# A change to a kernel

A Trainium2 kernel in Tile for eight cores. Each change is traced through the code before it is run; then its result is given, and at the end why.

## The inputs

From the reference program:

~~~python
D_MODEL = 2048
BATCH = 1
SEQ = 512
DEPTH = 1
HG_HEADS = 8
HG_HEAD_DIM = 128
HG_WIDTH = HG_HEADS * HG_HEAD_DIM
ML_HEADS = 4
ML_QK_DIM = 128
ML_V_DIM = 256
ML_QK_WIDTH = ML_HEADS * ML_QK_DIM
ML_V_WIDTH = ML_HEADS * ML_V_DIM
ML_CONV = 4
CHUNK = 64
D_FF = 5632
FFN_CONV = 3
EPS = 1e-6
SPLIT_SIZES = (HG_WIDTH, HG_WIDTH, HG_WIDTH, HG_WIDTH, 2 * ML_QK_WIDTH, ML_V_WIDTH, ML_V_WIDTH, ML_HEADS, ML_HEADS, D_MODEL, D_MODEL)
IN_WIDTH = sum(SPLIT_SIZES)
FG_OFFSET = sum(SPLIT_SIZES[:8])
kernel_name = "hybrid_hgrn2_mlstm_convffn_block"
_drawn_inputs = setup_float32
def setup_float32(seed: int = 0) -> dict:
    key = jax.random.key(0)
    ks = jax.random.split(key, 24)
    f32 = jnp.float32
    def nrm(k, shape, scale):
        return jax.random.normal(k, shape, f32) * scale
    def gains(k, shape):
        return 1.0 + nrm(k, shape, 0.05)
    b_in = nrm(ks[6], (DEPTH, IN_WIDTH), 0.02)
    b_in = b_in.at[:, FG_OFFSET:FG_OFFSET + ML_HEADS].add(jnp.linspace(3.0, 6.0, ML_HEADS, dtype=f32))
    return {
        "x": nrm(ks[0], (BATCH, SEQ, D_MODEL), 1.0),
        "norm_mix_pre": gains(ks[1], (DEPTH, D_MODEL)),
        "norm_mix_post": gains(ks[2], (DEPTH, D_MODEL)),
        "norm_ffn_pre": gains(ks[3], (DEPTH, D_MODEL)),
        "norm_ffn_post": gains(ks[4], (DEPTH, D_MODEL)),
        "w_in": nrm(ks[5], (DEPTH, D_MODEL, IN_WIDTH), D_MODEL ** -0.5),
        "b_in": b_in,
        "hg_lb_logits": nrm(ks[7], (DEPTH + 1, HG_WIDTH), 0.1),
        "hg_norm": gains(ks[8], (DEPTH, HG_WIDTH)),
        "ml_conv_w": nrm(ks[9], (DEPTH, ML_CONV, 2 * ML_QK_WIDTH), ML_CONV ** -0.5),
        "ml_conv_b": nrm(ks[10], (DEPTH, 2 * ML_QK_WIDTH), 0.02),
        "ml_norm": gains(ks[11], (DEPTH, ML_V_WIDTH)),
        "w_up_a": nrm(ks[12], (DEPTH, HG_WIDTH, D_MODEL), HG_WIDTH ** -0.5),
        "w_up_b": nrm(ks[13], (DEPTH, ML_V_WIDTH, D_MODEL), ML_V_WIDTH ** -0.5),
        "w_out": nrm(ks[14], (DEPTH, D_MODEL, D_MODEL), D_MODEL ** -0.5),
        "ffn_w_gate": nrm(ks[15], (DEPTH, D_MODEL, D_FF), D_MODEL ** -0.5),
        "ffn_w_up": nrm(ks[16], (DEPTH, D_MODEL, D_FF), D_MODEL ** -0.5),
        "ffn_conv_w": nrm(ks[17], (DEPTH, FFN_CONV, D_FF), FFN_CONV ** -0.5),
        "ffn_conv_b": nrm(ks[18], (DEPTH, D_FF), 0.02),
        "ffn_w_down": nrm(ks[19], (DEPTH, D_FF, D_MODEL), D_FF ** -0.5),
    }
def setup_float32(seed=0):
    import zlib
    import numpy as np
    out = dict(_drawn_inputs(seed))
    spreads = {}
    factors = {'hg_lb_logits': 6.629, 'ml_conv_b': 6.63, 'ffn_conv_b': 4.901}
    for name, (base, spread) in spreads.items():
        noise = np.random.default_rng([zlib.crc32(name.encode()), seed]).standard_normal(out[name].shape)
        drawn = base * np.exp(spread * noise) if base else spread * noise
        out[name] = __import__('jax').numpy.asarray(drawn.astype(out[name].dtype))
    for name, factor in factors.items():
        out[name] = (out[name] * factor).astype(out[name].dtype)
    return out
def setup_inputs():
    return {k: jnp.asarray(v).astype(jnp.bfloat16) for k, v in setup_float32(0).items()}
~~~

## The kernel

This version passes the check below.

~~~python
import numpy as np
from concourse import bass, mybir
BF = mybir.dt.bfloat16
F32 = mybir.dt.float32
ALU = mybir.AluOpType
ACT = mybir.ActivationFunctionType
AX = mybir.AxisListType
ALL = ("core_a", "core_b", "hbm")
EPS = 1e-6
D = 2048
T = 512
H = 256
K1 = 1024
def input_shard_spec():
    return {
        "norm_mix_post": (None, ALL),
        "norm_ffn_pre": (None, ALL),
        "norm_ffn_post": (None, ALL),
        "hg_lb_logits": (None, ALL),
        "hg_norm": (None, ALL),
        "ml_norm": (None, ALL),
        "w_up_a": (None, None, ALL),
        "w_up_b": (None, None, ALL),
        "w_out": (None, None, ALL),
        "ffn_w_gate": (None, None, ALL),
        "ffn_w_up": (None, None, ALL),
        "ffn_conv_w": (None, None, ALL),
        "ffn_conv_b": (None, ALL),
        "ffn_w_down": (None, None, ALL),
    }
def _tables():
    i = np.arange(128)
    le = (i[:, None] <= i[None, :])
    maskbig = np.where(le, 0.0, 1e4)
    hgmask = (le & (i[:, None] // 64 == i[None, :] // 64)).astype(np.float64)
    sel = np.zeros((8, 16))
    for r in range(8):
        sel[r, 0:8] = (np.arange(8) // 2 == r // 2)
        sel[r, 8:12] = (np.arange(4) == r // 2)
        sel[r, 12:16] = (np.arange(4) == r // 2)
    big = np.concatenate([le.astype(np.float64), maskbig, hgmask], axis=1)
    return np.eye(128, dtype=np.float32), big.astype(np.float32), sel.astype(np.float32)
def kernel(tc, ins, outs):
    nc = tc.nc
    V, S, PE, G, SP = nc.vector, nc.scalar, nc.tensor, nc.gpsimd, nc.sync
    out = outs[0]
    id_np, big_np, sel_np = _tables()
    id_d = nc.inline_tensor(id_np, name="tab_id")
    big_d = nc.inline_tensor(big_np, name="tab_big")
    sel_d = nc.inline_tensor(sel_np, name="tab_sel")
    x_d = ins["x"][0]
    win = ins["w_in"][0].rearrange("(k p) n -> p k n", p=128)
    bin_ = ins["b_in"][0]
    GROUPS = [list(range(8))]
    with (
        tc.sbuf_pool(name="P", bufs=1) as P,
        tc.sbuf_pool(name="C", bufs=1) as C,
        tc.psum_pool(name="ps", bufs=4) as PS,
        tc.manual_schedule(),
    ):
        def at(off_k, shape, dt, name):
            return P.tile(shape, dt, name=name, offset=int(off_k * K1))
        def region(lo, hi):
            pos = [lo * K1]
            def alloc(shape, dt, name):
                n = int(np.prod(shape[1:])) * (4 if dt == F32 else 2)
                t = P.tile(shape, dt, name=name, offset=int(pos[0]))
                pos[0] += -(-n // 32) * 32
                assert pos[0] <= hi * K1, name
                return t
            return alloc
        xt = [at(4 * j, [128, D], BF, f"x{j}") for j in range(4)]
        Wiv = at(16, [128, 16, 264], BF, "Wiv")
        Wqk = at(24.5, [128, 16, 128], BF, "Wqk")
        Wf = at(28.5, [128, 16, 128], BF, "Wf")
        Wq = at(32.5, [128, 16, 128], BF, "Wq")
        Wga = at(40, [128, 16, 256], BF, "Wga")
        Wog = at(48, [128, 16, 256], BF, "Wog")
        Wgb = at(56, [128, 16, 256], BF, "Wgb")
        hT = at(64, [128, 16, T], BF, "hT")
        qkrec = at(80, [128, 8, T], BF, "qkrec")
        Wfu = at(88.5, [128, 16, 640], BF, "Wfu")
        yrec = at(111, [128, 8, 2, T], BF, "yrec")
        Wua = at(127, [128, 8, 256], BF, "Wua")
        Wub = at(131, [128, 8, 256], BF, "Wub")
        mrec = at(135, [128, 8, 2, T], BF, "mrec")
        u_a = at(160, [128, 8, 2, H], BF, "u_a")
        junk = at(152, [128, D], BF, "junk")
        xo = at(108.5, [128, 4, 256], BF, "xo")
        sgf = at(152, [128, T], F32, "sgf")
        kk = at(154, [128, T], F32, "kk")
        expb = at(168, [128, T], F32, "expb")
        Mbc = at(170, [128, T], F32, "Mbc")
        Dt = at(172, [128, 4, 128], F32, "Dt")
        hn = at(174, [128, 4, 128], F32, "hn")
        bcum = at(170, [128, T], F32, "bcum")
        expn = at(158, [128, T], F32, "expn")
        RX = region(0, 16)
        RU = region(176, 190.6)
        RV = region(36.5, 40)
        ident_f = C.tile([128, 128], F32, name="ident_f")
        big = C.tile([128, 384], F32, name="big")
        tri, maskbig = big[:, 0:128], big[:, 128:256]
        ident = C.tile([128, 128], BF, name="ident")
        ones_bf = C.tile([128, 128], BF, name="ones_bf")
        hgmask = C.tile([128, 128], mybir.dt.uint16, name="hgmask")
        ones_f = C.tile([128, 128], F32, name="ones_f")
        mhalf = C.tile([128, 8], F32, name="mhalf")
        epsc = C.tile([128, 1], F32, name="epsc")
        sel = C.tile([128, 16], F32, name="sel")
        prow1 = C.tile([38, 128], BF, name="prow1")
        prowf = at(172, [4, 704], BF, "prowf")
        pf = C.tile([128, 80], F32, name="pf")
        bivb = C.tile([128, 520], BF, name="bivb")
        g3b = C.tile([128, 256], BF, name="g3b")
        ld = lambda dst, src: SP.dma_start(out=dst, in_=src)
        ld(xt[0][:], x_d[0:128, :])
        ld(xt[1][:], x_d[128:256, :])
        b1 = ins["b_in"][0:1, :]
        pid = SP.partition_id()
        head = pid // 2
        qkoff = (pid // 2) * 128 + (pid % 2) * 512
        paced = []
        def big_ld(dst, src, depth=2):
            i = SP.dma_start(out=dst, in_=src)
            if len(paced) >= depth:
                tc.add_manual_dep(i.ins, paced[-depth].ins.name,
                                  mybir.DependencyInfo(mybir.DependencyClass.Sync, mybir.DependencyReason.DATA))
            paced.append(i)
        wcol = lambda dst, off, n: big_ld(dst, win[:, :, bass.ds(off, n)])
        kview = lambda n, lo, hi: ins[n][0].rearrange("(k p) n -> p k n", p=128)[:, :, lo:hi]
        S.dma_start(out=ident_f[:], in_=id_d[:, :])
        S.dma_start(out=prow1[0:16, :], in_=ins["norm_mix_pre"][0].rearrange("(k p) -> k p", p=128))
        wcol(Wga[:], pid * 256 + 7176, 256)
        ld(xt[2][:], x_d[256:384, :])
        ld(xt[3][:], x_d[384:512, :])
        bg = bin_[7176:11272].rearrange("(m r p) -> m r p", m=2, p=128)
        for m in range(2):
            ld(prow1[22 + 2 * m:24 + 2 * m, :], bg[m, bass.ds(pid * 2, 2), :])
        ld(prow1[20:21, :], b1[:, bass.ds(qkoff + 4096, 128)])
        ld(prow1[21:22, :], ins["ml_conv_b"][0:1, bass.ds(qkoff, 128)])
        ld(prow1[26:30, :], ins["ml_conv_w"][0][:, bass.ds(qkoff, 128)])
        b4 = bin_[0:4096].rearrange("(m h p) -> m h p", m=4, p=128)
        ld(prow1[16:20, :], b4[:, bass.ds(pid, 1), :].rearrange("m o p -> m (o p)"))
        wcol(Wqk[:], qkoff + 4096, 128)
        ld(prow1[30:32, :], ins["hg_lb_logits"][:, :])
        ld(prow1[32:33, :], ins["hg_norm"][:, :])
        ld(prow1[33:34, :], ins["ml_norm"][:, :])
        ld(prow1[34:36, :], ins["norm_mix_post"][0].rearrange("(b p) -> b p", p=128))
        ld(prow1[36:38, :], ins["norm_ffn_pre"][0].rearrange("(b p) -> b p", p=128))
        wcol(Wf[:], pid * 128 + 1024, 128)
        ld(prowf[0:3, :], ins["ffn_conv_w"][0])
        ld(prowf[3:4, :], ins["ffn_conv_b"][0:1, :])
        ld(bivb[:, 0:128], b1[:, bass.ds(pid * 128 + 2048, 128)].broadcast_to([128, 128]))
        wcol(Wiv[:, :, 0:128], pid * 128 + 2048, 128)
        ld(bivb[:, 128:256], b1[:, bass.ds(pid * 128 + 5120, 128)].broadcast_to([128, 128]))
        ld(bivb[:, 256:264], b1[:, 7168:7176].broadcast_to([128, 8]))
        ld(Wiv[:, :, 256:264], win[:, :, 7168:7176])
        wcol(Wiv[:, :, 128:256], pid * 128 + 5120, 128)
        wcol(Wq[:], pid * 128, 128)
        ld(sel[:], sel_d[bass.ds(pid, 1), :].broadcast_to([128, 16]))
        ld(big[:], big_d[:, :])
        wcol(Wog[:, :, 0:128], pid * 128 + 6144, 128)
        ld(bivb[:, 264:392], b1[:, bass.ds(pid * 128 + 6144, 128)].broadcast_to([128, 128]))
        ld(bivb[:, 392:520], b1[:, bass.ds(pid * 128 + 3072, 128)].broadcast_to([128, 128]))
        wcol(Wog[:, :, 128:256], pid * 128 + 3072, 128)
        ld(xo[:], x_d.rearrange("(j p) d -> p j d", p=128)[:, :, bass.ds(pid * 256, 256)])
        ld(g3b[:], ins["norm_ffn_post"][0:1, :].broadcast_to([128, 256]))
        V.memset(ones_bf[:], 1.0)
        V.memset(ones_f[:], 1.0)
        V.memset(mhalf[:], -0.5)
        V.memset(epsc[:], EPS)
        V.tensor_copy(ident[:], ident_f[:])
        def rsq(dst, src, n, scale):
            V.tensor_scalar(dst, src, scale, EPS, ALU.mult, ALU.add)
            G.tensor_tensor(out=dst, in0=dst, in1=mhalf[:, 0:n], op=ALU.pow)
        nsem = [0]
        def send(cc, dst, src):
            sem = cc.sems[nsem[0]]
            nsem[0] += 1
            inc = cc.remote_dma_broadcast_einops(dst, src, remote_sem=sem, repeat="R p f -> S p R f")
            cc.wait_inc(sem, inc, acquire=[dst])
        hsl = [slice(0, H), slice(H, T)]
        ssr = [C.tile([128, 8, 2], F32, name=f"ssr{i}") for i in range(2)]
        strec = [C.tile([128, 8, 6], F32, name=f"strec{i}") for i in range(2)]
        hqb = C.tile([128, 1], F32, name="hqb")
        ssx = C.tile([128, 4], F32, name="ssx")
        sga = C.tile([128, 2, T], BF, name="sga")
        sgb = C.tile([128, 2, T], BF, name="sgb")
        xoT = C.tile([128, 2, T], BF, name="xoT")
        uu = [u_a, None]
        W1 = region(0, 16)
        def mm16(p, W, c0, n0, n1, k0=0, k1=16):
            for k in range(k0, k1):
                PE.matmul(p[:], W[:, k, c0:c0 + 128], hT[:, k, n0:n1], start=(k == 0), stop=(k == 15))
        def proj(W, c0, n0, n1, tag="mm"):
            p = PS.tile([128, n1 - n0], F32, name="pp", tag=tag)
            mm16(p, W, c0, n0, n1)
            return p
        def gate_half(W, dst, col, hh, blocks):
            for b in blocks:
                p = proj(W, b * 128, hh * H, (hh + 1) * H)
                S.activation(dst[:, b, hsl[hh]], p[:], ACT.Sigmoid, bias=pf[:, col + b:col + b + 1])
        qab = {}
        def up_part(hh, b):
            sl = hsl[hh]
            qa = PS.tile([128, H], F32, name="qa", tag="mm")
            for r in range(8):
                PE.matmul(qa[:], Wua[:, r, b * 128:(b + 1) * 128], yrec[:, r, 0, sl], start=(r == 0), stop=(r == 7))
            qb = PS.tile([128, H], F32, name="qb", tag="mm")
            for r in range(8):
                PE.matmul(qb[:], Wub[:, r, b * 128:(b + 1) * 128], yrec[:, r, 1, sl], start=(r == 0), stop=(r == 7))
            qab[hh, b] = qa, qb
        def up_merge(cc, hh, b):
            sl = hsl[hh]
            qa, qb = qab[hh, b]
            i = 2 * hh + b
            V.tensor_tensor(m1[b][:], qa[:], sga[:, b, sl], ALU.mult)
            V.tensor_tensor(m2[b][:], qb[:], sgb[:, b, sl], ALU.mult)
            V.tensor_tensor(mg[i][:], m1[b][:], m2[b][:], ALU.add)
            send(cc, mrec[:, :, b, sl], mg[i][:])
        def wout_half(cc, hh):
            sl = hsl[hh]
            for b in range(2):
                p = PS.tile([128, H], F32, name="pmo", tag="mm")
                for i in range(16):
                    bb, r = i // 8, i % 8
                    PE.matmul(p[:], Wout[:, 2 * r + bb, b * 128:(b + 1) * 128], mrec[:, r, bb, sl],
                              start=(i == 0), stop=(i == 15))
                g1c = pf[:, 34 + b:35 + b]
                S.activation(sqs[b][:, 0, :], p[:], ACT.Square)
                V.tensor_scalar(mo1[:, b, sl], p[:], g1c, None, ALU.mult)
                S.activation(sqs[b][:, 2, :], p[:], ACT.Square, scale=g1c)
                V.tensor_tensor(sqs[b][:, 1, :], mo1[:, b, sl], xoT[:, b, sl], ALU.mult)
        def wout_stats(cc, hh):
            pst = PS.tile([128, 6], F32, name="pst", tag="ra", bufs=2)
            for jj in range(2):
                for s in (0, 2, 1):
                    for b in range(2):
                        PE.matmul(pst[:, jj * 3 + s:jj * 3 + s + 1], sqs[b][:, s, jj * 128:(jj + 1) * 128],
                                  ones_bf[:, 0:1], start=(b == 0), stop=(b == 1))
            V.tensor_copy(stt[hh][:], pst[:])
            send(cc, strec[hh][:], stt[hh][:])
        def stats(hh):
            h2 = slice(2 * hh, 2 * hh + 2)
            V.tensor_reduce(st6[:], strec[hh][:].rearrange("p r s -> p s r"), AX.X, ALU.add)
            s3 = st6[:].rearrange("p (j s) -> p j s", s=3)
            rsq(r1[:, h2], s3[:, :, 0], 2, 1.0 / D)
            bcast(r1, r1b, hh)
            V.tensor_tensor(t2[:], s3[:, :, 2], r1[:, h2], ALU.mult)
            V.scalar_tensor_tensor(t2[:], s3[:, :, 1], 2.0, t2[:], ALU.mult, ALU.add)
            V.tensor_tensor(t2[:], t2[:], r1[:, h2], ALU.mult)
            V.tensor_tensor(t2[:], t2[:], ssx[:, h2], ALU.add)
            rsq(r2[:, h2], t2[:], 2, 1.0 / D)
        def bcast(rc, rb, hh):
            pb = PS.tile([128, 2, 128], F32, name="pb", tag="ra", bufs=2)
            for jj in range(2):
                PE.matmul(pb[:, jj, :], rc[:, 2 * hh + jj:2 * hh + jj + 1].broadcast_to([128, 128]), ident_f[:],
                          start=True, stop=True)
            S.copy(rb[:, hsl[hh]], pb[:].rearrange("p j t -> p (j t)"))
        def make_u(cc, hh):
            sl = hsl[hh]
            rb = r1b[:, sl].rearrange("p (o t) -> p o t", o=1).broadcast_to([128, 2, H])
            V.tensor_tensor(x2T[:, :, sl], mo1[:, :, sl], rb, ALU.mult)
            V.tensor_tensor(x2T[:, :, sl], x2T[:, :, sl], xoT[:, :, sl], ALU.add)
            for b in range(2):
                V.tensor_scalar(us[hh][:, b, :], x2T[:, b, sl], pf[:, 36 + b:37 + b], None, ALU.mult)
                send(cc, uu[hh][:, :, b, :], us[hh][:, b, :])
        with tc.collective(
            replica_groups=GROUPS,
            shared_outs=[qkrec[:], yrec[:], mrec[:], ssr[0][:], ssr[1][:], u_a[:], strec[0][:]],
            sems=15,
        ) as cc:
            warm = PS.tile([128, 128], F32, name="warm", tag="ro", bufs=2)
            def keep_warm(n):
                for _ in range(n):
                    PE.matmul(warm[:], ones_bf[:], ones_bf[:], start=True, stop=True)
            keep_warm(44)
            ssp = C.tile([128, 8], F32, name="ssp")
            rx = C.tile([128, 4], F32, name="rx")
            diag = [C.tile([128, 128], BF, name=f"diag{j}") for j in range(4)]
            XS = 1152
            cj = lambda t, j: t[:, j:j + 1]
            def xss(j):
                S.activation(junk[:, 0:XS], xt[j][:, 0:XS], ACT.Square, accum_out=cj(ssp, 2 * j))
                V.scalar_tensor_tensor(junk[:, XS:], xt[j][:, XS:], 1.0, xt[j][:, XS:], ALU.mult, ALU.mult,
                                       accum_out=cj(ssp, 2 * j + 1))
            def xrs(j):
                V.tensor_tensor(cj(ssx, j), cj(ssp, 2 * j), cj(ssp, 2 * j + 1), ALU.add)
                rsq(cj(rx, j), cj(ssx, j), 1, 1.0 / D)
            def xdiag(j):
                V.tensor_scalar(diag[j][:], ident[:], cj(rx, j), None, ALU.mult)
            def xtr(hh, k):
                pt = PS.tile([128, H], F32, name="pt", tag=("ra", "ro")[k % 2], bufs=2)
                for jj in range(2):
                    j = 2 * hh + jj
                    if j == 1 and k == 0:
                        keep_warm(22)
                    PE.matmul(pt[:, jj * 128:(jj + 1) * 128], xt[j][:, k * 128:(k + 1) * 128], diag[j][:],
                              start=True, stop=True)
                dst = hT[:, k, hsl[hh]]
                if k % 2 == 0:
                    S.activation(dst, pt[:], ACT.Copy, scale=pf[:, k:k + 1])
                else:
                    V.tensor_scalar(dst, pt[:], pf[:, k:k + 1], None, ALU.mult)
            xss(0)
            xrs(0)
            pfp = PS.tile([128, 72], BF, name="pfp", tag="ro", bufs=2)
            PE.transpose(pfp[:, 0:16], prow1[0:16, :], ident[0:16, 0:16])
            keep_warm(22)
            xss(1)
            xdiag(0)
            xrs(1)
            V.tensor_copy(pf[:, 0:16], pfp[:, 0:16])
            xdiag(1)
            pga = [PS.tile([128, H], F32, name="pga", tag="mm") for _ in range(2)]
            for k in range(20):
                if k < 16:
                    xtr(0, k)
                if k in (6, 11):
                    xss(2 if k == 6 else 3)
                if k in (8, 13):
                    xrs(2 if k == 8 else 3)
                if k in (10, 15):
                    xdiag(2 if k == 10 else 3)
                if k >= 4:
                    for b in range(2):
                        mm16(pga[b], Wga, b * 128, 0, H, k - 4, k - 3)
            pqk = PS.tile([128, T], F32, name="pqk", tag="mm")
            for k in range(17):
                if k < 16:
                    xtr(1, k)
                if k >= 1:
                    PE.matmul(pqk[:, 0:H], Wqk[:, k - 1, :], hT[:, k - 1, 0:H], start=(k == 1), stop=(k == 16))
            pfp2 = PS.tile([128, 72], BF, name="pfp2", tag="ro", bufs=2)
            PE.transpose(pfp2[:, 0:38], prow1[:], ident[0:38, 0:38])
            V.tensor_copy(pf[:, 16:38], pfp2[:, 16:38])
            for b in range(2):
                S.activation(sga[:, b, 0:H], pga[b][:], ACT.Sigmoid, bias=pf[:, 22 + b:23 + b])
            V.tensor_tensor(pf[:, 38:40], pf[:, 34:36], pf[:, 36:38], ALU.mult)
            V.tensor_scalar(hqb[:], pf[:, 16:17], 0.5, None, ALU.mult)
            uq = RX([128, 3 + T], BF, "uq")
            acq = RX([128, T], F32, "acq")
            sgc = RX([128, T], BF, "sgc")
            qk1 = RX([128, T], BF, "qk1")
            qkT = RX([128, 2, T], BF, "qkT")
            G.memset(uq[:, 0:3], 0.0)
            reset = RU([128, T], BF, "reset")
            at_sb = RU([128, 4, 128], BF, "at_sb")
            kz = RU([128, 4, 2, 128], BF, "kz")
            iv = RU([128, 4, 257], BF, "iv")
            qz = RX([128, 4, 2, 128], BF, "qz")
            G.memset(reset[:], 1.0)
            G.memset(reset[:].rearrange("p (n c) -> p n c", c=64)[:, :, 0:1], 0.0)
            G.memset(iv[:, :, 256:257], 1.0)
            G.memset(at_sb[:], 0.0)
            G.memset(kz[:], 0.0)
            G.memset(qz[:], 0.0)
            p = pqk
            for k in range(16):
                PE.matmul(pqk[:, H:], Wqk[:, k, :], hT[:, k, H:], start=(k == 0), stop=(k == 15))
            S.activation(uq[:, 3:], p[:], ACT.Identity, bias=pf[:, 20:21])
            V.tensor_scalar(acq[:], uq[:, 3:], pf[:, 29:30], pf[:, 21:22], ALU.mult, ALU.add)
            for j in range(3):
                V.scalar_tensor_tensor(acq[:], uq[:, j:j + T], pf[:, 26 + j:27 + j], acq[:], ALU.mult, ALU.add)
            S.activation(sgc[:], acq[:], ACT.Sigmoid)
            V.tensor_tensor(qk1[:], acq[:], sgc[:], ALU.mult)
            send(cc, qkrec[:], qk1[:])
            SP.dma_start(out=qkT[:], in_=qkrec[:, bass.ds(head * 2, 2), :])
            big_ld(Wgb[:], win[:, :, bass.ds(pid * 256 + 9224, 256)])
            big_ld(Wua[:], kview("w_up_a", 0, 256))
            big_ld(Wub[:], kview("w_up_b", 0, 256))
            qT, kT = qkT[:, 0, :], qkT[:, 1, :]
            lbc = C.tile([128, 3], F32, name="lbc")
            dl = C.tile([128, 1], F32, name="dl")
            V.tensor_tensor(dl[:], pf[:, 30:31], pf[:, 31:32], ALU.subtract)
            S.activation(lbc[:, 0:1], dl[:], ACT.Sigmoid)
            S.activation(lbc[:, 1:2], dl[:], ACT.Sigmoid, scale=-1.0)
            V.tensor_scalar(lbc[:, 2:3], lbc[:, 1:2], -1.0, None, ALU.mult)
            g8 = C.tile([128, 4, 8], F32, name="g8")
            gt = C.tile([128, 4, 2], F32, name="gt")
            thq = RX([128, T], BF, "thq")
            ki = RX([128, T], BF, "ki")
            ke = RX([128, 8, 64], BF, "ke")
            kef = ke[:].rearrange("p n c -> p (n c)")
            ebv = expb[:].rearrange("p (n c) -> p n c", c=64)
            piv = {}
            def iv_mm(j):
                piv[j] = p = PS.tile([128, 264], F32, name="piv", tag="mm")
                for k in range(16):
                    PE.matmul(p[:], hT[:, k, j * 128:(j + 1) * 128], Wiv[:, k, :], start=(k == 0), stop=(k == 15))
            def iv_evac(j):
                V.tensor_tensor(iv[:, j, 0:256], piv[j][:, 0:256], bivb[:, 0:256], ALU.add)
            def g8_evac(j):
                V.tensor_tensor(g8[:, j, :], piv[j][:, 256:264], bivb[:, 256:264], ALU.add)
            p = proj(Wf, 0, 0, T)
            S.activation(sgf[:], p[:], ACT.Sigmoid, bias=pf[:, 17:18])
            V.tensor_scalar(kk[:], sgf[:], lbc[:, 2:3], lbc[:, 1:2], ALU.mult, ALU.add)
            S.activation(sgf[:], sgf[:], ACT.Ln, scale=lbc[:, 1:2], bias=lbc[:, 0:1])
            V.tensor_tensor_scan(bcum[:], reset[:], sgf[:], 0.0, ALU.mult, ALU.add)
            S.activation(expn[:], bcum[:], ACT.Exp, scale=-1.0)
            S.activation(expb[:], bcum[:], ACT.Exp)
            iv_mm(0)
            pff = PS.tile([128, 24], BF, name="pff", tag="ro", bufs=2)
            for i in range(6):
                w = 128 if i < 5 else 64
                PE.transpose(pff[0:w, 4 * i:4 * i + 4], prowf[:, i * 128:i * 128 + w], ident[0:4, 0:4])
            g8_evac(0)
            iv_evac(0)
            V.tensor_copy(pf[:, 40:60], pff[:, 0:20])
            V.tensor_copy(pf[0:64, 60:64], pff[0:64, 20:24])
            iv_mm(1)
            V.tensor_tensor(ki[:], kk[:], expn[:], ALU.mult)
            V.tensor_tensor(ke[:], ki[:].rearrange("p (n c) -> p n c", c=64),
                            ebv[:, :, 63:64].broadcast_to([128, 8, 64]), ALU.mult)
            V.tensor_copy(hgmask[:], big[:, 256:384])
            g8_evac(1)
            iv_evac(1)
            g1 = C.tile([128, 4], F32, name="g1")
            lnw = C.tile([128, 1], F32, name="lnw")
            ebase = C.tile([128, 4], F32, name="ebase")
            V.memset(ebase[:], float(np.e))
            S.activation(lnw[:], ones_f[:, 0:1], ACT.Ln)
            iv_mm(2)
            g8_evac(2)
            iv_evac(2)
            pk = PS.tile([128, 4, 128], BF, name="pk", tag="ro", bufs=2)
            for i in range(4):
                PE.transpose(pk[:, i, :], kef[:, i * 128:(i + 1) * 128], ident[:])
            S.copy(kz[0:64, :, 0, :], pk[0:64])
            S.copy(kz[64:128, :, 1, :], pk[64:128])
            Wout = at(152, [128, 16, 256], BF, "Wout")
            for c in range(0, 16, 4):
                big_ld(Wout[:, c:c + 4, :], kview("w_out", 0, 256)[:, c:c + 4, :])
            for c in range(0, 16, 2):
                big_ld(Wfu[:, c:c + 2, :], kview("ffn_w_up", 0, 640)[:, c:c + 2, :])
            iv_mm(3)
            g8_evac(3)
            lf = C.tile([128, 4], F32, name="lf")
            Bc = C.tile([128, 4], F32, name="Bc")
            ac = C.tile([128, 4], F32, name="ac")
            em = C.tile([128, 4], F32, name="em")
            lnc = C.tile([128, 1], F32, name="lnc")
            V.memset(lnc[:], 0.5 * float(np.log(128.0)))
            V.tensor_tensor(g8[:], g8[:], sel[:, 8:16].rearrange("p (o h) -> p o h", o=1).broadcast_to([128, 4, 8]),
                            ALU.mult)
            V.tensor_reduce(gt[:], g8[:].rearrange("p j (g h) -> p j g h", h=4), AX.X, ALU.add)
            igv, fgv = gt[:, :, 0], gt[:, :, 1]
            V.scalar_tensor_tensor(g1[:], fgv, -1.0, fgv, ALU.mult, ALU.min)
            G.tensor_tensor(out=g1[:], in0=ebase[:], in1=g1[:], op=ALU.pow)
            S.activation(g1[:], g1[:], ACT.Ln, bias=ones_f[:, 0:1])
            iv_evac(3)
            pq = PS.tile([128, T], F32, name="pq", tag="mm")
            mm16(pq, Wq, 0, 0, T, 0, 4)
            pkv = [PS.tile([128, 4, 128], F32, name=f"pkv{i}", tag=("ro", "ra")[i], bufs=2) for i in range(2)]
            def kv_mm(n):
                PE.matmul(pkv[n // 4][:, n % 4, :], kz[:, n // 2, n % 2, :], iv[:, n // 2, 0:128], start=True, stop=True)
            Sb = RU([128, 7, 128], BF, "Sb")
            Sf = RU([128, 2, 128], F32, "Sf")
            def state(n):
                p = pkv[n // 4][:, n % 4, :]
                if n == 0:
                    V.tensor_copy(Sf[:, 1, :], p)
                else:
                    V.scalar_tensor_tensor(Sf[:, (n + 1) % 2, :], Sf[:, n % 2, :], ebv[:, n, 63:64], p,
                                           ALU.mult, ALU.add)
                G.tensor_copy(Sb[:, n, :], Sf[:, (n + 1) % 2, :])
            pog = []
            og_at = [0, 0]
            def og(n):
                for _ in range(n):
                    j, k = og_at
                    if j == 4:
                        return
                    if k == 0:
                        pog.append(PS.tile([128, 256], F32, name="pog", tag="mm"))
                    PE.matmul(pog[j][:], hT[:, k, j * 128:(j + 1) * 128], Wog[:, k, :], start=(k == 0), stop=(k == 15))
                    og_at[1] += 1
                    if og_at[1] == 16:
                        og_at[0], og_at[1] = j + 1, 0
            ogs = RU([128, 4, 256], BF, "ogs")
            th = P.tile([128, 4, 256], BF, name="th", offset=1056)
            def og_evac(j):
                V.tensor_tensor(ogs[:, j, :], pog[j][:], bivb[:, 264:520], ALU.add)
                S.activation(th[:, j, :], ogs[:, j, :], ACT.Tanh, scale=0.5)
            for n in range(7):
                kv_mm(n)
            mm16(pq, Wq, 0, 0, T, 4, 8)
            state(0)
            state(1)
            V.scalar_tensor_tensor(lf[:], fgv, 0.0, g1[:], ALU.min, ALU.subtract)
            pB = PS.tile([128, 4], F32, name="pB", tag="ro", bufs=2)
            PE.matmul(pB[:], tri, lf[:], start=True, stop=False, skip_group_check=True)
            for j in range(3):
                PE.matmul(pB[:, j + 1:4], ones_f[:], lf[:, 0:3 - j], start=False, stop=(j == 2), skip_group_check=True)
            for n in range(2, 4):
                state(n)
            V.tensor_tensor(ac[:], igv, pB[:], ALU.subtract)
            V.tensor_copy(Bc[:], pB[:])
            for n in range(4, 7):
                state(n)
            mm16(pq, Wq, 0, 0, T, 8, 12)
            pa = PS.tile([128, T], F32, name="pa", tag="ra", bufs=2)
            for j in range(4):
                PE.matmul(pa[:, j * 128:(j + 1) * 128], ac[:, j:j + 1].broadcast_to([128, 128]), ident_f[:],
                          start=True, stop=True)
            V.tensor_tensor_scan(Mbc[:], ones_f[:, 0:1].broadcast_to([128, T]), pa[:], 0.0, ALU.mult, ALU.max)
            mm16(pq, Wq, 0, 0, T, 12, 16)
            S.activation(thq[:], pq[:], ACT.Tanh, scale=0.5, bias=hqb[:])
            psT = PS.tile([128, 4, 128], F32, name="psT", tag="ro", bufs=2)
            for j in range(4):
                sl = slice(j * 128, (j + 1) * 128)
                PE.matmul(psT[:, j, :], kT[:, sl], qT[:, sl], start=True, stop=True)
            pk2 = PS.tile([128, 3, 128], BF, name="pk2", tag="ro", bufs=2)
            for j in range(3):
                PE.transpose(pk2[:, j, :], kT[:, j * 128:(j + 1) * 128], ident[:])
            ss4 = C.tile([128, 4], F32, name="ss4")
            jk = RX([128, 128], BF, "jk")
            po = {}
            def hg_out(hh):
                po[hh] = p = PS.tile([128, 2, 128], F32, name="po", tag="ra", bufs=2)
                for jj in range(2):
                    j = 2 * hh + jj
                    PE.matmul(p[:, jj, :], at_sb[:, j, :], iv[:, j, 0:128], start=True, stop=False)
                    if j:
                        PE.matmul(p[:, jj, :], qz[:, j, 0, :], Sb[:, 2 * j - 1, :], start=False, stop=False)
                    PE.matmul(p[:, jj, :], qz[:, j, 1, :], Sb[:, 2 * j, :], start=False, stop=True)
                for jj in range(2):
                    S.activation(jk[:], p[:, jj, :], ACT.Square, accum_out=ss4[:, 2 * hh + jj:2 * hh + jj + 1])
            Db = RU([128, 4, 128], BF, "Db")
            gb = RV([128, 3, 128], BF, "gb")
            qp = RV([128, 3, 128], BF, "qp")
            Pm = RU([128, 4, 128], BF, "Pm")
            kt2 = RV([128, 3, 128], BF, "kt2")
            Cf = RU([128, 2, 129], F32, "Cf")
            Cb = RV([128, 3, 129], BF, "Cb")
            e5 = C.tile([128, 5], F32, name="e5")
            Mend = Mbc[:].rearrange("p (j t) -> p j t", t=128)[:, :, 127]
            def dts(hh):
                for j in (2 * hh, 2 * hh + 1):
                    Mj = Mbc[:, j * 128:(j + 1) * 128]
                    V.scalar_tensor_tensor(Dt[:, j, :], Mj, ac[:, j:j + 1], maskbig, ALU.subtract, ALU.max)
                S.activation(Db[:, 2 * hh:2 * hh + 2, :], Dt[:, 2 * hh:2 * hh + 2, :], ACT.Exp, scale=-1.0)
            def pms(hh):
                h2 = slice(2 * hh, 2 * hh + 2)
                V.tensor_tensor(Pm[:, h2, :], psT[:, h2, :], Db[:, h2, :], ALU.mult)
            def gbe(j):
                S.activation(gb[:, j, :], Mbc[:, 128 * j + 128:128 * j + 256], ACT.Exp, scale=-1.0,
                             bias=Mbc[:, 128 * j + 127:128 * j + 128])
            V.tensor_tensor(e5[:, 0:3], ac[:, 0:3], Mend[:, 0:3], ALU.subtract)
            V.tensor_tensor(e5[:, 3:5], Mend[:, 0:2], Mend[:, 1:3], ALU.subtract)
            S.activation(e5[:], e5[:], ACT.Exp)
            dts(0)
            for j in range(3):
                S.activation(kt2[:, j, :], pk2[:, j, :], ACT.Copy, scale=e5[:, j:j + 1])
            gbe(0)
            qe = RX([128, T], BF, "qe")
            V.scalar_tensor_tensor(qe[:], pq[:], pf[:, 16:17], expb[:], ALU.add, ALU.mult)
            pms(0)
            V.tensor_tensor(qp[:, 0, :], qT[:, 128:256], gb[:, 0, :], ALU.mult)
            for c in range(2):
                q4 = lambda t: t[:].rearrange("p (j c t) -> p j c t", c=2, t=64)[:, :, c, :]
                V.scalar_tensor_tensor(qz[:, :, c, 64 * c:64 * c + 64], q4(thq), 1.0, q4(qe), ALU.add, ALU.mult)
            og(12)
            pc = PS.tile([128, 3, 129], F32, name="pc", tag="mm")
            for j in range(3):
                PE.matmul(pc[:, j, :], kt2[:, j, :], iv[:, j, 128:257], start=True, stop=True)
            V.tensor_copy(Cf[:, 1, :], pc[:, 0, :])
            G.tensor_copy(Cb[:, 0, :], Cf[:, 1, :])
            pM = PS.tile([128, 4], F32, name="pM", tag="ro", bufs=2)
            for j in range(4):
                PE.matmul(pM[:, j:j + 1], Mbc[:, j * 128:(j + 1) * 128], ident_f[:, 0:1], start=True, stop=True)
            V.tensor_tensor(em[:], pM[:], Bc[:], ALU.add)
            S.activation(em[:], em[:], ACT.Exp, scale=-1.0, bias=lnc[:])
            dts(1)
            pat = PS.tile([128, 4, 128], F32, name="pat", tag="ra", bufs=2)
            for i in range(4):
                for c in range(2):
                    PE.matmul(pat[:, i, 64 * c:64 * c + 64], ki[:, i * 128:(i + 1) * 128],
                              qz[:, i, c, 64 * c:64 * c + 64], start=True, stop=True)
            gbe(1)
            gbe(2)
            for j in range(1, 3):
                V.scalar_tensor_tensor(Cf[:, (j + 1) % 2, :], Cf[:, j % 2, :], e5[:, 2 + j:3 + j], pc[:, j, :],
                                       ALU.mult, ALU.add)
                G.tensor_copy(Cb[:, j, :], Cf[:, (j + 1) % 2, :])
            pms(1)
            V.copy_predicated(at_sb[:], hgmask[:].rearrange("p (o t) -> p o t", o=1).broadcast_to([128, 4, 128]), pat[:])
            for j in range(1, 3):
                V.tensor_tensor(qp[:, j, :], qT[:, 128 * j + 128:128 * j + 256], gb[:, j, :], ALU.mult)
            SQ = 0.5 * 128.0 ** -0.5
            ssl = C.tile([128, 4], F32, name="ssl")
            den = C.tile([128, 4], F32, name="den")
            rden = C.tile([128, 4], F32, name="rden")
            sst = C.tile([128, 8, 2], F32, name="sst")
            ssum = C.tile([128, 2], F32, name="ssum")
            rdb = C.tile([128, 4], F32, name="rdb")
            rda = C.tile([128, 4], F32, name="rda")
            ybt = P.tile([128, 4, 128], BF, name="ybt", offset=3104)
            yg = RX([128, 4, 128], BF, "yg")
            ya = P.tile([128, T], BF, name="ya", offset=4128)
            yb = RX([128, T], BF, "yb")
            dga = [P.tile([128, 128], BF, name=f"dga{j}", offset=int(K1 * (168 + j / 4))) for j in range(4)]
            dgb = [P.tile([128, 128], BF, name=f"dgb{j}", offset=int(K1 * (169 + j / 4))) for j in range(4)]
            def ml_out(hh):
                pn = PS.tile([128, 2, 129], F32, name="pn", tag="mm")
                h2 = slice(2 * hh, 2 * hh + 2)
                for j in (2 * hh, 2 * hh + 1):
                    jj = j - 2 * hh
                    PE.matmul(pn[:, jj, :], Pm[:, j, :], iv[:, j, 128:257], start=True, stop=(j == 0))
                    if j:
                        PE.matmul(pn[:, jj, :], qp[:, j - 1, :], Cb[:, j - 1, :], start=False, stop=True)
                V.scalar_tensor_tensor(den[:, h2], pn[:, :, 128], -1.0, em[:, h2], ALU.mult, ALU.max)
                V.tensor_tensor(den[:, h2], den[:, h2], pn[:, :, 128], ALU.max)
                V.reciprocal(rden[:, h2], den[:, h2])
                for j in (2 * hh, 2 * hh + 1):
                    V.tensor_scalar(hn[:, j, :], pn[:, j - 2 * hh, 0:128], rden[:, j:j + 1], None, ALU.mult)
                    S.activation(jk[:], hn[:, j, :], ACT.Square, accum_out=ssl[:, j:j + 1])
                send(cc, ssr[hh][:], ssl[:, h2])
            def hg_norm(hh):
                h2 = slice(2 * hh, 2 * hh + 2)
                rsq(rda[:, h2], ss4[:, h2], 2, SQ * SQ / 128)
                V.scalar_tensor_tensor(ogs[:, h2, 128:256], th[:, h2, 128:256], 1.0, ogs[:, h2, 128:256], ALU.add, ALU.mult)
                V.tensor_tensor(yg[:, h2, :], po[hh][:], ogs[:, h2, 128:256], ALU.mult)
                for j in (2 * hh, 2 * hh + 1):
                    V.tensor_scalar(dga[j][:], ident[:], rda[:, j:j + 1], None, ALU.mult)
            def ml_norm(hh):
                h2 = slice(2 * hh, 2 * hh + 2)
                V.scalar_tensor_tensor(ybt[:, h2, :], th[:, h2, 0:128], 1.0, hn[:, h2, :], ALU.add, ALU.mult)
                V.tensor_tensor(sst[:], ssr[hh][:], sel[:, 0:8].rearrange("p (r o) -> p r o", o=1).broadcast_to([128, 8, 2]),
                                ALU.mult)
                V.tensor_reduce(ssum[:], sst[:].rearrange("p r s -> p s r"), AX.X, ALU.add)
                rsq(rdb[:, h2], ssum[:], 2, 1.0 / 256)
                for j in (2 * hh, 2 * hh + 1):
                    V.tensor_scalar(dgb[j][:], ident[:], rdb[:, j:j + 1], None, ALU.mult)
            def y_send(hh, which):
                src, dg, dst, gain, sc = ((yg, dga, ya, 32, 0.5 * SQ), (ybt, dgb, yb, 33, 0.5))[which]
                py = PS.tile([128, H], F32, name="py", tag="ro", bufs=2)
                for jj in range(2):
                    PE.matmul(py[:, jj * 128:(jj + 1) * 128], src[:, 2 * hh + jj, :], dg[2 * hh + jj][:], start=True, stop=True)
                V.tensor_scalar(dst[:, hsl[hh]], py[:], pf[:, gain:gain + 1], sc, ALU.mult, ALU.mult)
                send(cc, yrec[:, :, which, hsl[hh]], dst[:, hsl[hh]])
            og(8)
            ml_out(0)
            og_evac(0)
            hg_out(0)
            og(4)
            ml_out(1)
            og(8)
            og_evac(1)
            hg_out(1)
            hg_norm(0)
            og(14)
            y_send(0, 0)
            ml_norm(0)
            og(100)
            og_evac(2)
            og_evac(3)
            hg_norm(1)
            pgb = [PS.tile([128, H], F32, name="pgb", tag="mm") for _ in range(2)]
            y_send(0, 1)
            mm16(pgb[0], Wgb, 0, 0, H)
            y_send(1, 0)
            ml_norm(1)
            mm16(pgb[1], Wgb, 128, 0, H)
            for b in range(2):
                px = PS.tile([128, T], BF, name="px", tag="ra", bufs=2)
                for j in range(4):
                    PE.transpose(px[:, j * 128:(j + 1) * 128], xo[:, j, b * 128:(b + 1) * 128], ident[:])
                V.tensor_copy(xoT[:, b, :], px[:])
            y_send(1, 1)
            for b in range(2):
                S.activation(sgb[:, b, 0:H], pgb[b][:], ACT.Sigmoid, bias=pf[:, 24 + b:25 + b])
            Wfg = at(16, [128, 16, 640], BF, "Wfg")
            Wtl = at(36, [128, 16, 128], BF, "Wtl")
            for c in range(0, 16, 2):
                big_ld(Wfg[:, c:c + 2, :], kview("ffn_w_gate", 0, 640)[:, c:c + 2, :])
            for c in range(0, 16, 8):
                big_ld(Wtl[:, c:c + 8, 0:64], kview("ffn_w_gate", 640, 704)[:, c:c + 8, :])
                big_ld(Wtl[:, c:c + 8, 64:128], kview("ffn_w_up", 640, 704)[:, c:c + 8, :])
            m1 = [W1([128, H], BF, f"m1{i}") for i in range(2)]
            m2 = [W1([128, H], BF, f"m2{i}") for i in range(2)]
            mg = [W1([128, H], BF, f"mg{i}") for i in range(4)]
            mo1 = W1([128, 2, T], BF, "mo1")
            us = [W1([128, 2, H], BF, f"us{i}") for i in range(2)]
            sqs = [W1([128, 3, H], BF, f"sqs{i}") for i in range(2)]
            x2T = W1([128, 2, T], BF, "x2T")
            x2s = W1([128, 4, 256], BF, "x2s")
            stt = [C.tile([128, 6], F32, name=f"stt{i}") for i in range(2)]
            r1 = C.tile([128, 4], F32, name="r1")
            r2 = C.tile([128, 4], F32, name="r2")
            t2 = C.tile([128, 2], F32, name="t2")
            st6 = C.tile([128, 6], F32, name="st6")
            r1b = at(15, [128, T], BF, "r1b")
            for b in range(2):
                up_part(0, b)
                up_merge(cc, 0, b)
            gate_half(Wga, sga, 22, 1, (0, 1))
            wout_half(cc, 0)
            pgb = [PS.tile([128, H], F32, name="pgb", tag="mm") for _ in range(2)]
            mm16(pgb[0], Wgb, 0, H, T, 0, 12)
            wout_stats(cc, 0)
            mm16(pgb[0], Wgb, 0, H, T, 12, 16)
            mm16(pgb[1], Wgb, 128, H, T)
            for b in range(2):
                S.activation(sgb[:, b, H:], pgb[b][:], ACT.Sigmoid, bias=pf[:, 24 + b:25 + b])
            stats(0)
            up_part(1, 0)
            make_u(cc, 0)
            up_merge(cc, 1, 0)
            up_part(1, 1)
            up_merge(cc, 1, 1)
        arec = at(40, [128, 8, 6, T], BF, "arec")
        uu[1] = at(168, [128, 8, 2, H], BF, "u_b")
        Wd = at(111, [128, 8, 5, 256], BF, "Wd")
        Wdt = at(131, [128, 4, 256], BF, "Wdt")
        wd = ins["ffn_w_down"][0].rearrange("(r f) e -> f r e", f=704)
        for i in range(5):
            for r in range(0, 8, 4):
                big_ld(Wd[:, r:r + 4, i, :], wd[i * 128:(i + 1) * 128, r:r + 4, :])
        for par in range(2):
            big_ld(Wdt[64 - 64 * par:128 - 64 * par, :, :],
                   wd[640:704].rearrange("p (m two) e -> p m two e", two=2)[:, :, par, :])
        W2 = region(0, 4)
        r2b = W2([128, T], F32, "r2b")
        fact = [W2([128, H], BF, f"fact{i}") for i in range(4)]
        W5 = region(133, 135)
        ge = [W5([128, H], BF, f"ge{i}") for i in range(2)]
        um = [W5([128, H], BF, f"um{i}") for i in range(2)]
        W6 = region(108.5, 111)
        acc = [W6([128, H], F32, f"facc{i}") for i in range(2)]
        nblk = [0]
        gp = [C.tile([128, 2 + H], BF, name=f"gp{i}") for i in range(2)]
        halo = C.tile([128, 6, 2], BF, name="halo")
        def ffn_mm(W, c0, hh):
            p = PS.tile([128, H], F32, name="pf", tag="mm")
            for i in range(16):
                b, r = i // 8, i % 8
                PE.matmul(p[:], W[:, 2 * r + b, c0:c0 + 128], uu[hh][:, r, b, :], start=(i == 0), stop=(i == 15))
            return p
        def ffn_evac(cc, i, hh, pg, pu):
            n = nblk[0]
            nblk[0] += 1
            hs = hsl[hh]
            a, g, u, f = acc[n % 2], ge[n % 2], um[n % 2], fact[n % 4]
            q = gp[n % 2]
            P_ = slice(0, 128 if i < 5 else 64)
            O_ = P_ if i < 5 else slice(64, 128)
            wc = lambda j: pf[P_, 40 + 4 * i + j:41 + 4 * i + j]
            G.tensor_copy(q[P_, 0:2], halo[P_, i, :])
            V.tensor_tensor(q[P_, 2:], pg[P_, :], r2b[P_, hs], ALU.mult)
            if hh == 0:
                G.tensor_copy(halo[P_, i, :], q[P_, H:])
            V.tensor_scalar(a[P_, :], q[P_, 2:], wc(2), None, ALU.mult)
            for j in (1, 0):
                V.scalar_tensor_tensor(a[P_, :], q[P_, j:j + H], wc(j), a[P_, :], ALU.mult, ALU.add)
            S.activation(g[O_, :], a[P_, :], ACT.Gelu_apprx_tanh, bias=wc(3))
            V.tensor_tensor(u[O_, :], pu[O_, :], r2b[O_, hs], ALU.mult)
            V.tensor_tensor(f[O_, :], u[O_, :], g[O_, :], ALU.mult)
            send(cc, arec[O_, :, i, hs], f[O_, :])
        def ffn_block(cc, i, hh):
            if i < 5:
                pg = ffn_mm(Wfg, i * 128, hh)
                pu = ffn_mm(Wfu, i * 128, hh)
            else:
                pg = pu = ffn_mm(Wtl, 0, hh)
            ffn_evac(cc, i, hh, pg, pu)
        def tails(hh):
            for m in range(4):
                S.copy(arec[0:64, 2 * m, 5, hsl[hh]], arec[64:128, 2 * m + 1, 5, hsl[hh]])
        nsem[0] = 0
        with tc.collective(replica_groups=GROUPS, shared_outs=[uu[1][:], strec[1][:], arec[:]], sems=15) as cc:
            G.memset(halo[:], 0.0)
            pg0 = ffn_mm(Wfg, 0, 0)
            bcast(r2, r2b, 0)
            pu0 = ffn_mm(Wfu, 0, 0)
            ffn_evac(cc, 0, 0, pg0, pu0)
            wout_half(cc, 1)
            pg1 = ffn_mm(Wfg, 128, 0)
            wout_stats(cc, 1)
            pu1 = ffn_mm(Wfu, 128, 0)
            ffn_evac(cc, 1, 0, pg1, pu1)
            pg2 = ffn_mm(Wfg, 256, 0)
            stats(1)
            make_u(cc, 1)
            pu2 = ffn_mm(Wfu, 256, 0)
            ffn_evac(cc, 2, 0, pg2, pu2)
            bcast(r2, r2b, 1)
            for i in range(3, 6):
                ffn_block(cc, i, 0)
            for i in range(6):
                ffn_block(cc, i, 1)
                if i == 1:
                    tails(0)
            tails(1)
        frec = at(135, [128, 8, 4, 129], F32, "frec")
        x2r = at(176, [128, 8, 4, 256], BF, "x2r")
        nsem[0] = 0
        with tc.collective(replica_groups=GROUPS, shared_outs=[frec[:], x2r[:]], sems=5) as cc:
            for b in range(2):
                px = PS.tile([128, 4, 128], BF, name="px2", tag="ra", bufs=2)
                for j in range(4):
                    PE.transpose(px[:, j, :], x2T[:, b, j * 128:(j + 1) * 128], ident[:])
                V.tensor_copy(x2s[:, :, b * 128:(b + 1) * 128], px[:])
            send(cc, x2r[:].rearrange("p r j e -> p r (j e)"), x2s[:].rearrange("p j e -> p (j e)"))
            W3 = region(152, 160)
            ffs = [W3([128, 129], F32, f"ffs{j}") for j in range(4)]
            jk3 = W3([128, 256], BF, "jk3")
            W7 = region(4, 13)
            ot = [W7([128, D], BF, f"ot{i}") for i in range(2)]
            s3 = C.tile([128, 4], F32, name="s3")
            r3 = C.tile([128, 4], F32, name="r3")
            def down(j):
                sl = slice(j * 128, (j + 1) * 128)
                p = PS.tile([128, 256], F32, name="pd", tag="mm")
                for i in range(5):
                    for r in range(8):
                        PE.matmul(p[:], arec[:, r, i, sl], Wd[:, r, i, :], start=(i == 0 and r == 0), stop=False)
                for m in range(4):
                    PE.matmul(p[:], arec[:, 2 * m, 5, sl], Wdt[:, m, :], start=False, stop=(m == 3))
                V.tensor_tensor(ffs[j][:, 0:128].bitcast(BF), p[:], g3b[:], ALU.mult)
                S.activation(jk3[:], p[:], ACT.Square, accum_out=ffs[j][:, 128:129])
                send(cc, frec[:, :, j, :], ffs[j][:])
            def final(j):
                V.tensor_reduce(s3[:, j:j + 1], frec[:, :, j, 128:129].rearrange("p r o -> p o r"), AX.X, ALU.add)
                rsq(r3[:, j:j + 1], s3[:, j:j + 1], 1, 1.0 / D)
                o = ot[j % 2][:].rearrange("p (r e) -> p r e", r=8)
                ff = frec[:, :, j, 0:128].bitcast(BF)
                NS = 6
                S.activation(o[:, NS:], ff[:, NS:, :], ACT.Copy, scale=r3[:, j:j + 1])
                V.tensor_scalar(o[:, 0:NS], ff[:, 0:NS, :], r3[:, j:j + 1], None, ALU.mult)
                G.tensor_tensor(out=o[:, NS:], in0=o[:, NS:], in1=x2r[:, NS:, j, :], op=ALU.add)
                V.tensor_tensor(o[:, 0:NS], o[:, 0:NS], x2r[:, 0:NS, j, :], ALU.add)
                SP.dma_start(out=out[0, j * 128:(j + 1) * 128, 0:NS * 256], in_=ot[j % 2][:, 0:NS * 256])
                SP.dma_start(out=out[0, j * 128:(j + 1) * 128, NS * 256:], in_=ot[j % 2][:, NS * 256:])
            down(0)
            down(1)
            final(0)
            down(2)
            final(1)
            down(3)
            final(2)
            final(3)
~~~

## The check

Each version is built for the chip and then run in the instruction-level simulator with its race detector on. The run must end, and the outputs must be finite and agree with the reference within bounds. A version can fail by a data race, a semaphore race, a deadlock, NaN or inf, wrong values, a read of memory that it has not written, or a refusal by the build. The simulator fills memory that was never written with NaN and refuses most reads of bytes that still belong to an earlier tile. Tile gives a tile its slot at its first write; tiles of one tag take their slots in the order in which the code first writes them, while other ready work may be reordered; a deadlock over slots is found when the kernel is built. The race detector takes semaphore waits and drains, with what follows from them, as order. Queue order serves between TensorE's matmuls and transposes, except in the row-tile case below; on another engine it does not order a compute instruction's write after an earlier compute instruction's read, whatever the distance. It also counts as data races, when nothing orders them, two engines on one PSUM bank and 32-partition quadrant, reads included; two matmuls from different row tiles of one tiling mode into one bank and quadrant; and two Pool instructions in which different Q7 cores both read or both write the same 16 partitions, the cores being counted from each operand's start partition. A wait on an engine's compute instruction covers its earlier compute instructions. Most reads of SBUF or PSUM bytes last written under another tensor's name are refused, padding included.

## Change 1, to the kernel above

~~~diff
--- before.py
+++ after.py
@@ -643,34 +643,33 @@
             og(8)
             ml_out(0)
             og_evac(0)
+            og(12)
             hg_out(0)
-            og(4)
+            og_evac(1)
+            og(16)
             ml_out(1)
-            og(8)
-            og_evac(1)
+            hg_norm(0)
+            og_evac(2)
             hg_out(1)
-            hg_norm(0)
-            og(14)
+            pgb = [PS.tile([128, H], F32, name="pgb", tag="mm") for _ in range(2)]
+            mm16(pgb[0], Wgb, 0, 0, H, 0, 8)
             y_send(0, 0)
             ml_norm(0)
-            og(100)
-            og_evac(2)
+            mm16(pgb[0], Wgb, 0, 0, H, 8, 16)
+            mm16(pgb[1], Wgb, 128, 0, H, 0, 8)
+            y_send(0, 1)
+            ml_norm(1)
+            mm16(pgb[1], Wgb, 128, 0, H, 8, 16)
+            og(16)
             og_evac(3)
-            hg_norm(1)
-            pgb = [PS.tile([128, H], F32, name="pgb", tag="mm") for _ in range(2)]
-            y_send(0, 1)
-            mm16(pgb[0], Wgb, 0, 0, H)
-            y_send(1, 0)
-            ml_norm(1)
-            mm16(pgb[1], Wgb, 128, 0, H)
+            for b in range(2):
+                S.activation(sgb[:, b, 0:H], pgb[b][:], ACT.Sigmoid, bias=pf[:, 24 + b:25 + b])
             for b in range(2):
                 px = PS.tile([128, T], BF, name="px", tag="ra", bufs=2)
                 for j in range(4):
                     PE.transpose(px[:, j * 128:(j + 1) * 128], xo[:, j, b * 128:(b + 1) * 128], ident[:])
                 V.tensor_copy(xoT[:, b, :], px[:])
-            y_send(1, 1)
-            for b in range(2):
-                S.activation(sgb[:, b, 0:H], pgb[b][:], ACT.Sigmoid, bias=pf[:, 24 + b:25 + b])
+            hg_norm(1)
             Wfg = at(16, [128, 16, 640], BF, "Wfg")
             Wtl = at(36, [128, 16, 128], BF, "Wtl")
             for c in range(0, 16, 2):
@@ -692,9 +691,12 @@
             t2 = C.tile([128, 2], F32, name="t2")
             st6 = C.tile([128, 6], F32, name="st6")
             r1b = at(15, [128, T], BF, "r1b")
-            for b in range(2):
-                up_part(0, b)
-                up_merge(cc, 0, b)
+            up_part(0, 0)
+            up_merge(cc, 0, 0)
+            y_send(1, 1)
+            up_part(0, 1)
+            up_merge(cc, 0, 1)
+            y_send(1, 0)
             gate_half(Wga, sga, 22, 1, (0, 1))
             wout_half(cc, 0)
             pgb = [PS.tile([128, H], F32, name="pgb", tag="mm") for _ in range(2)]
~~~

### Trace

1. The diff by hunk.
 - Hunk 1, top: `og(12)` goes before `hg_out(0)`; `og_evac(1)`, `og(16)`, `ml_out(1)`, `hg_norm(0)`, `og_evac(2)`, `hg_out(1)` are re-sequenced. Touches `pog`, `pn` (tag mm), `po` (tag ra), `ogs`, `th`.
 - Hunk 1, middle: `pgb` is allocated earlier and its `mm16` calls are split 0–8 and 8–16; `y_send(0, 0)`, `ml_norm(0)`, `y_send(0, 1)`, `ml_norm(1)` sit between the pieces; `og(16)` and `og_evac(3)` come after them.
 - Hunk 1, end: the `sgb` sigmoids move before the `px` transposes (tag ra); `hg_norm(1)` moves after `px`.
 - Hunk 2: the `up_part`/`up_merge` loop is unrolled; `y_send(1, 1)` and `y_send(1, 0)` go between and after. Touches `yrec`, send semaphores, the region at 0–16 KiB.

2. `og` counts. The earlier `og(12)` gives pog[0] k=0..11. `og(8)` gives pog[0] k=12..15 and pog[1] k=0..3. The new `og(12)` gives pog[1] k=4..15. The first `og(16)` gives all of pog[2]; the second gives all of pog[3]. Each `og_evac(j)` follows its own group's `stop`: `og_evac(1)` after the 12, `og_evac(2)` after the first 16, `og_evac(3)` after the second. Every accumulation is whole.

3. Tag mm, 4 banks. First writes in order: pq, pog0, pc, pog1, pn0, pog2, pn1, pgb0, pgb1, pog3, then qa, qb.
 - At pn0, pq has had its last read in `qe`.
 - At pog2, `og_evac(0)` has read pog0.
 - At pn1, pc and pn0 have had their readers issued.
 - At pgb0, pog2 is read by the earlier `og_evac(2)`.
 - At qa, the two sigmoids and `og_evac(3)` stand earlier.
 No first write waits on a reader coded after it.

4. Tag ra, 2 banks. `hg_norm(1)`, which reads po[1], now follows both px tiles. Does px b=1 need po[1]'s bank, with `V.tensor_copy(xoT...)` queued before `hg_norm(1)` on Vector? If banks rotated strictly, this would be a cycle. The unchanged code settles the policy: tag ro gets psT, pk2, pM in that order, and psT is held until `pms(1)`, which is coded after `V.tensor_tensor(em[:], pM[:], ...)`. Strict rotation would give pM psT's bank and block that queue in the same way, yet the printed version builds and passes. Banks thus come from whichever is free: px b=0 takes po[0]'s bank (last read in `hg_norm(0)`), and px b=1 takes it again after the copy. The suspicion closes.

5. Semaphores. Sends in the first collective: 1 qkrec, 2 ssr, 4 yrec, 4 mrec, 1 strec, 2 u, which is 14 of 15. Each send draws a fresh `cc.sems[nsem[0]]`; the new order is the same on all cores. No index is reused.

6. `hg_norm(0)` reads `th[:, 0:2, 128:256]`, `ogs[:, 0:2, 128:256]`, and po[0]. `og_evac(0)` and `og_evac(1)` wrote slices 0 and 1 earlier, and `hg_out(0)` wrote po[0]. Closed. `ml_norm(0)` reads `th[:, 0:2, 0:128]`, `hn[:, 0:2]` and `ssr[0]`; all are written or received earlier.

7. `ml_norm(1)` is moved. With hh=1, `h2 = slice(2, 4)`, and its first line is
 `V.scalar_tensor_tensor(ybt[:, h2, :], th[:, h2, 0:128], 1.0, hn[:, h2, :], ALU.add, ALU.mult)`.
 Reads: `hn[:, 2:4]`, written in `ml_out(1)`, earlier; `th[:, 2, 0:128]`, written in `og_evac(2)`, earlier; `th[:, 3, 0:128]`. Who writes the last? Only `S.activation(th[:, j, :], ogs[:, j, :], ACT.Tanh, scale=0.5)` with j=3, in `og_evac(3)`. In the new text the order is `y_send(0, 1)`, `ml_norm(1)`, `mm16(pgb[1], ... 8, 16)`, `og(16)`, `og_evac(3)`. The write is therefore coded after the read, and even pog[3] has no matmul yet. Before the diff, `og_evac(3)` stood ahead of `ml_norm(1)`.

8. Can ordering save the read? Tile derives dependencies from code order, so it sees a read followed by a write and makes the Scalar write wait for the Vector read. There is no path that runs the Tanh of j=3 first. The order is thus definite, not a race.

9. What do those bytes hold? `th` lies at offset 1056, `[128, 4, 256]` bf16, 2048 bytes, so 1056..3104. Slice 3 is 1056+1536=2592..3104, and the half read is 2592..2848. In RX, `uq` takes 515×2=1030 bytes, padded to 1056; `acq`, `[128, 512]` F32, takes 1056..3104. The bytes read were last written under the name `acq`, during the convolution, and `th[:, 3]` has had no write under its own name. The simulator refuses such a read.

10. The rest of the moved code. `hg_norm(1)` stands after `og_evac(3)`, so `ogs[:, 2:4]` and `th[:, 2:4]` are written by then. `y_send(1, 1)` uses `ybt`, `dgb[2..3]`; `y_send(1, 0)` uses `yg`, `dga[2..3]`: both producers stand earlier.

11. Overlap in 0–16 KiB with the later y sends. `up_merge(0, 0)` writes m1[0] 0..512, m2[0] 1024..1536, mg[0] 2048..2560; `up_merge(0, 1)` writes m1[1] 512..1024, m2[1] 1536..2048, mg[1] 2560..3072. `ybt` is 3104..4128 and `yg` sits at 12576..13600 (after jk at 12320 and before, per RX: qe 12576..13600, so this needs correcting).

12. Correction by the RX sum: uq 1056, acq 3104, sgc 4128, qk1 5152, qkT 7200, qz 9248, thq 10272, ki 11296, ke 12320, jk 12576, qe 13600, yg 14624, yb 15648 are the ends. `yg` is 13600..14624 and `yb` 14624..15648. Neither meets m1, m2 or mg; mo1 and `r1b` over ya and yb are written only after both sends. This part closes.

13. `up_part(0, b)` reads `yrec` columns 0..255 for both `which`, received through `y_send(0, 0)` and `y_send(0, 1)`, which stand earlier. The half-1 sends come before `up_part(1, 0)`.

14. Weighing: banks, semaphores and overlaps close. One fault remains and is certain on every schedule: `ml_norm(1)` reads `th[:, 3, 0:128]` before `og_evac(3)` writes it, over bytes still belonging to `acq`. The forecast is a refused read of another tile's data.

Verdict before the run: it reads memory that it has not written, or goes out of bounds (chance of passing: 3 in 100).

### Result

The version read memory that it had not written, or went out of bounds.

~~~text
concourse.bass_interp.WorkerFailure: Worker process crashed during simulation: 1 (exit code 1), 2 (exit code 1), 4 (exit code 1), 5 (exit code 1), 6 (exit code 1)
Worker 1 raised RuntimeError: Attempt to read data for sbuf tensor th_726 (id: 93) accessed memory that's potentially conflicting with
- acq_513 (line 67, id: 65)
(The other workers' errors are in this exception's `raised`, and on stderr.)
~~~

## Trying a fix

Steps 7 and 9 found this fault: the message's `th_726` (id 93) is `th`, whose slice 3 `ml_norm(1)` reads before `og_evac(3)`; `acq_513` (id 65) is `acq`, the older owner of those bytes. The read has to follow `og_evac(3)`; no other normalisation call has this slip.

~~~diff
--- before.py
+++ after.py
@@ -659,8 +659,8 @@
             mm16(pgb[1], Wgb, 128, 0, H, 0, 8)
             y_send(0, 1)
-            ml_norm(1)
             mm16(pgb[1], Wgb, 128, 0, H, 8, 16)
             og(16)
             og_evac(3)
+            ml_norm(1)
             for b in range(2):
                 S.activation(sgb[:, b, 0:H], pgb[b][:], ACT.Sigmoid, bias=pf[:, 24 + b:25 + b])
~~~

With `ml_norm(1)` behind `og_evac(3)`, both slices of `th` that it reads are written. It still precedes `y_send(1, 1)` and the first write of `m2[0]` over `th`. PSUM first writes and the 14 semaphores keep their order and count. The main remaining risk is tag ra: `po[1]` stays live until `hg_norm(1)` while both `px` tiles must pass through the other bank. That needs allocation from free banks, which the printed `psT`, `pk2`, `pM` sequence supports. Chance of passing: 88 in 100.

The patched version passed the check.

The pass confirms that placing `ml_norm(1)` behind `og_evac(3)` cures the fault; the patched version was not run on a chip. It also bears out the forecast's reading of tag ra in this order. The patch gives up having `ml_norm(1)` coded before the last half of `pgb[1]` and `og(16)`. Moving `og(16)` and `og_evac(3)` ahead of `ml_norm(1)` instead would also supply the write; that was not tried.

## Why change 1 failed

By the stated check, most reads of bytes last written under another tensor's name are refused. Before the change, `og_evac(3)` stood ahead of `ml_norm(1)`. The code settles that a chip would be harmed: the Vector read precedes the Tanh, so float32 `acq` bits, read as bf16, would go through `ybt` into columns 384..511 of the `which` = 1 half of `yrec`, the last 128 positions of the sequence (not run).

The trace in hindsight. The forecast's cause is the real one; steps 7 and 9 decided it, and both hold.

One statement is false. Step 11 says "`yg` sits at 12576..13600"; that is `qe`, and `yg` is 13600..14624. Step 12 puts this right itself.

Step 4 inferred from the passing code's psT, pk2 and pM that a free bank is taken rather than strict rotation. The patched version keeps both px tiles before `hg_norm(1)`, so that doubt is settled for this order. Its pass also covers the semaphore and bank orders of steps 3 and 5.

To carry over. When calls that write or read a tile slice by slice are re-sequenced, list for each slice that a call reads the lines that write it, and check that they are coded earlier, down to the last slice. This holds whether or not the tile overlies an earlier tensor: where it does, the early read of a slice that has had no write under its own name meets that tensor's bytes, and elsewhere memory that was never written.
